# A change to a kernel

A Trainium2 kernel in raw Bass. Each change is traced through the code before it is run; then its result is given, and at the end why.

## The inputs

From the reference program:

~~~python
D_MODEL = 1024
BATCH = 1
SEQ = 1024
DEPTH = 1
HEAD_DIM = 64
BLOCK = 128
WINDOW = 128
A_Q_HEADS = 8
A_KV_HEADS = 2
A_GROUP = A_Q_HEADS // A_KV_HEADS
B_HEADS = 8
N_BRANCHES = 2
ROPE_THETA = 10000.0
RMS_EPS = 1e-6
_ffn_raw = (8 * D_MODEL + 2) // 3
D_FF = ((_ffn_raw + 255) // 256) * 256
A_Q_W = A_Q_HEADS * HEAD_DIM
A_KV_W = A_KV_HEADS * HEAD_DIM
B_W = B_HEADS * HEAD_DIM
GATE_W = N_BRANCHES * D_MODEL
IN_SPLITS = [A_Q_W, A_KV_W, A_KV_W, B_W, B_W, B_W, B_HEADS, GATE_W]
IN_OFFSETS = list(np.cumsum(IN_SPLITS)[:-1])
IN_W = int(sum(IN_SPLITS))
N_ADA = 6
kernel_name = "hybrid_swa_sink_fox_gated_block"
_drawn_inputs = setup_inputs
def setup_inputs(seed: int = 0) -> dict:
    key = jax.random.key(seed)
    ks = jax.random.split(key, 20)
    f32 = jnp.float32
    nrm = lambda k, shape, s: jax.random.normal(k, shape, f32) * s
    x = nrm(ks[0], (BATCH, SEQ, D_MODEL), 1.0)
    c = nrm(ks[1], (BATCH, D_MODEL), 1.0)
    positions = jnp.broadcast_to(jnp.arange(SEQ, dtype=jnp.int32), (BATCH, SEQ))
    w_ada = nrm(ks[2], (DEPTH, D_MODEL, N_ADA * D_MODEL), 0.5 * D_MODEL ** -0.5)
    b_ada = nrm(ks[3], (DEPTH, N_ADA * D_MODEL), 0.01)
    g_pre_mix = 1.0 + nrm(ks[4], (DEPTH, D_MODEL), 0.05)
    g_post_mix = 1.0 + nrm(ks[5], (DEPTH, D_MODEL), 0.05)
    w_in = nrm(ks[6], (DEPTH, D_MODEL, IN_W), D_MODEL ** -0.5)
    b_f = 1.0 + nrm(ks[7], (DEPTH, B_HEADS), 0.1)
    sinks = nrm(ks[8], (DEPTH, A_Q_HEADS), 0.5)
    w_branch_a = nrm(ks[9], (DEPTH, A_Q_W, D_MODEL), A_Q_W ** -0.5)
    w_branch_b = nrm(ks[10], (DEPTH, B_W, D_MODEL), B_W ** -0.5)
    w_out = nrm(ks[11], (DEPTH, D_MODEL, D_MODEL), D_MODEL ** -0.5)
    g_pre_ffn = 1.0 + nrm(ks[12], (DEPTH, D_MODEL), 0.05)
    g_post_ffn = 1.0 + nrm(ks[13], (DEPTH, D_MODEL), 0.05)
    w_ffn_in = nrm(ks[14], (DEPTH, D_MODEL, 2 * D_FF), D_MODEL ** -0.5)
    w_ffn_out = nrm(ks[15], (DEPTH, D_FF, D_MODEL), D_FF ** -0.5)
    return {"x": x, "c": c, "positions": positions, "w_ada": w_ada, "b_ada": b_ada,
            "g_pre_mix": g_pre_mix, "g_post_mix": g_post_mix, "w_in": w_in, "b_f": b_f,
            "sinks": sinks, "w_branch_a": w_branch_a, "w_branch_b": w_branch_b,
            "w_out": w_out, "g_pre_ffn": g_pre_ffn, "g_post_ffn": g_post_ffn,
            "w_ffn_in": w_ffn_in, "w_ffn_out": w_ffn_out}
def setup_inputs(seed=0):
    import zlib
    import numpy as np
    out = dict(_drawn_inputs(seed))
    spreads = {}
    factors = {'b_ada': 3.299, 'b_f': 4.09, 'sinks': 8.0, 'g_post_ffn': 2.702}
    for name, (base, spread) in spreads.items():
        noise = np.random.default_rng([zlib.crc32(name.encode()), seed]).standard_normal(out[name].shape)
        drawn = base * np.exp(spread * noise) if base else spread * noise
        out[name] = __import__('jax').numpy.asarray(drawn.astype(out[name].dtype))
    for name, factor in factors.items():
        out[name] = (out[name] * factor).astype(out[name].dtype)
    return out
~~~

## The kernel

This version passes the check below. Parts that the changes do not touch are left out, as marked.

~~~python
from contextlib import ExitStack
import math
import concourse.bass as bass
from concourse import mybir
F32 = mybir.dt.float32
F32R = mybir.dt.float32r
BF16 = mybir.dt.bfloat16
I32 = mybir.dt.int32
ALU = mybir.AluOpType
ACT = mybir.ActivationFunctionType
P = 128
HALF = 64
NT = 512
EPS = 1e-6
BIG = 3.0e38
# ... lines 16 to 21 left out
def hybrid_layer(nc, x, c, positions, w_ada, b_ada, g_pre_mix, g_post_mix, w_in, b_f, sinks,
                 w_branch_a, w_branch_b, w_out, g_pre_ffn, g_post_ffn, w_ffn_in, w_ffn_out,
                 inv_freq, out):
    S, D = x.shape[1], x.shape[2]
    NTOK = S // P
    KD = D // P
    CH = S // NT
    FT = w_ffn_out.shape[1] // P
    DFF = FT * P
    HD = HALF
    A_Q, A_KV, B_H = sinks.shape[1], 2, b_f.shape[1]
# ... lines 33 to 39 left out
    C_G = C_F + B_H
    VB_W, VA_W = B_H * HD, A_KV * HD
    WV = VB_W + B_H + VA_W
    SM = 1.0 / math.sqrt(HD)
# ... lines 44 to 48 left out
    KB = 1024
    def at(name, off, shape, dt=F32):
        return nc.alloc_sbuf_tensor_at(name, shape, dt, offset=base + off)
    cursor = [0]
    def small(name, shape, dt=F32):
        size = 2 if dt == BF16 else 4
        for n in shape[1:]:
            size *= n
        o = cursor[0]
        cursor[0] += (size + 31) // 32 * 32
        return at(name, o, shape, dt)
    ident = small("ident", [P, P])
    tri = small("tri", [P, P])
    ones = small("ones", [P, P])
    band = small("band", [P, 2 * P])
# ... lines 64 to 66 left out
    adac = small("adac", [P, 48])
    a_mix = small("a_mix", [P, KD])
    a_ffn = small("a_ffn", [P, KD])
    gm_col = small("gm_col", [P, 2 * KD])
    invf = small("invf", [P, 1])
    sgn = small("sgn", [P, 1])
# ... lines 73 to 80 stand in the diff
    z = small("z", [P, NTOK, B_H])
    credit = small("credit", [P, 8])
    scratch = small("scratch", [P, 1])
    ssq_b = small("ssq_b", [P, NTOK])
    var = small("var", [P, 32])
    rms = small("rms", [P, 32])
    rstd = small("rstd", [P, 32])
# ... lines 88 to 90 left out
    R0 = W0 + 24 * KB
    R_SIZE = nc.sbuf_usable_end - base - R0
    assert R_SIZE >= int(128.5 * KB), R_SIZE
    act_hl = [at(f"act_{s}", H0 + i * 32 * KB, [P, KD, S], F32R) for i, s in enumerate(("hi", "lo"))]
    wraw = at("wraw", W0, [P, 2, KD, P])
    w_hl = [at(f"w_{s}", W0 + (1 + i) * 8 * KB, [P, 2, KD, P], F32R) for i, s in enumerate(("hi", "lo"))]
    wada = at("wada", R0, [P, 2, KD, NT])
    posi = at("posi", R0 + 32 * KB, [P, S], I32)
    ang = at("ang", R0 + 32 * KB, [P, S])
    turns = at("turns", R0 + 36 * KB, [P, S])
    wv_hl = [at(f"wv_{s}", R0 + 40 * KB + i * 4 * KD * WV, [P, KD, WV], F32R) for i, s in enumerate(("hi", "lo"))]
    wvraw = at("wvraw", W0, [P, KD, WV])
    XIN = 40 * KB + 8 * KD * WV
    xin = at("xin", R0 + XIN, [P, NTOK, D])
    CS = XIN + 32 * KB
    cs = at("cs", R0 + CS, [P, 2, 2, S])
    htmp = at("htmp", R0 + CS + 8 * KB, [P, 2, NT])
    junk = at("junk", R0 + CS + 12 * KB, [P, D])
    prow = at("prow", H0, [88, P])
    vb_hl = at("vb_hl", R0, [P, NTOK, B_H, 2, HD], F32R)
    va_hl = at("va_hl", R0 + 32 * KB, [P, NTOK, A_KV, 2, HD], F32R)
# ... lines 112 to 117 stand in the diff
    ostage = at("ostage", R0 + 100 * KB, [P, 4, P])
    o_sb = at("o_sb", R0 + 102 * KB, [P, 2, P])
    fg = [at(f"fg{i}", R0 + 103 * KB + 256 * i, [P, NTOK, B_H]) for i in range(7)]
    absz, ez, onep, lnp, corr, nlf, pref = fg
    ncum = at("ncum", R0 + 106 * KB, [B_H, S])
    ob_hl = [at(f"ob_{s}", R0 + 32 * i * KB, [P, KD, S], F32R) for i, s in enumerate(("hi", "lo"))]
    merged = at("merged", R0 + 64 * KB, [P, KD, S])
    sg = at("sg", R0 + 96 * KB, [P, 4, NT])
    adaraw = at("adaraw", R0 + XIN + 24 * KB, [P, 2, KD, P])
    grow = at("grow", R0 + CS, [P, 2, D])
    woraw = at("woraw", R0 + CS + 8 * KB, [P, 2, D])
    xr = at("xr", R0 + 64 * KB, [P, 2, D])
    x1 = at("x1", R0 + 72 * KB, [P, 2, D])
    xn = at("xn", R0 + 80 * KB, [P, 4, D])
    htmp2 = at("htmp2", R0 + 96 * KB, [P, 2, NT])
    junk2 = at("junk2", R0 + 100 * KB, [P, D])
    diag = at("diag", R0 + 96 * KB, [P, 4, P])
    act_ff = at("act_ff", R0, [P, FT, S])
    sl = at("sl", R0 + XIN + 24 * KB, [P, 4, NT])
    w2raw = at("w2raw", R0 + 88 * KB, [P, 2, NT])
    w2_hl = [at(f"w2_{s}", R0 + (92 + 4 * i) * KB, [P, 2, NT], F32R) for i, s in enumerate(("hi", "lo"))]
    ah_hl = [at(f"ah_{s}", H0 + 8 * i * KB, [P, 2, S], F32R) for i, s in enumerate(("hi", "lo"))]
    y0 = at("y0", H0 + 16 * KB, [P, NTOK, NT])
    x1r = at("x1r", H0 + 32 * KB, [P, 4, D])
    fin = at("fin", H0 + 48 * KB, [P, 2, D])
    junk3 = at("junk3", H0 + 56 * KB, [P, D])
    PAIRS = 8
    NU = PAIRS * NTOK * 2
    def parts(u):
        return u // 16, (u % 16) // 2, u % 2
    def width(u):
        p, i, _ = parts(u)
        return P * (min(i + 1, 2) if p < 4 else i + 1)
# ... lines 151 to 156 stand in the diff
        return v[:, 0] if lo else v.rearrange("p a d -> p (a d)")
    p_groups = {}
    o_group = {}
# ... lines 160 to 168 stand in the diff
            for b0 in range(0, nb, 4):
# ... lines 170 to 176 stand in the diff
    for p in range(PAIRS - 1):
# ... lines 178 to 193 stand in the diff
    N_BR = 3 * KD
    N_FF = N_ATT + N_BR
    N_ADA = 4 * KD
    def h_bank(g):
        return g % 4 if g < 2 * KD else 2 + g % 2
    def y_bank(t):
        return (0, 2, 4, 6, 0, 4, 6, 0)[t]
    with ExitStack() as ctx:
        PS = ctx.enter_context(nc.psum_tensor("PS", [P, 8, NT], F32))
        def sem(name):
            return ctx.enter_context(nc.semaphore(name))
# ... lines 205 to 210 left out
        cum_in = [sem("cum_in0"), sem("cum_in1")]
# ... lines 212 to 214 left out
        xt_ready, h_hi, h_tmp, h_lo = sem("xt_ready"), sem("h_hi"), sem("h_tmp"), sem("h_lo")
        ssq_ok, var_ok, rms_ok, xn_ok = sem("ssq_ok"), sem("var_ok"), sem("rms_ok"), sem("xn_ok")
        reduced, tables = sem("reduced"), sem("tables")
        wv_hi_ok, wv_split = sem("wv_hi_ok"), sem("wv_split")
        v_ready, v_hi_ok, v_taken = sem("v_ready"), sem("v_hi_ok"), sem("v_taken")
        absz_ok, ez_ok, onep_ok, lnp_ok, nlf_ok = sem("absz_ok"), sem("ez_ok"), sem("onep_ok"), sem("lnp_ok"), sem("nlf_ok")
        cum_ready, cum_taken, cum_out = sem("cum_ready"), sem("cum_taken"), sem("cum_out")
        w_hi_ok, w_split = sem("w_hi_ok"), sem("w_split")
        proj_ready, proj_hi, proj_taken = sem("proj_ready"), sem("proj_hi"), sem("proj_taken")
        rope_sum, rope_hi, rope_done = sem("rope_sum"), sem("rope_hi"), sem("rope_done")
        s_ready, s_taken, p_ready = sem("s_ready"), sem("s_taken"), sem("p_ready")
        grp_ready, grp_hi, grp_lo = sem("grp_ready"), sem("grp_hi"), sem("grp_lo")
        pv_done, o_taken = sem("pv_done"), sem("o_taken")
        o_out = [sem(f"o_out{i}") for i in range(4)]
        dve_step, pool_step, act_step = sem("dve_step"), sem("pool_step"), sem("act_step")
        ob_in, ob_hi_ok, ob_split = sem("ob_in"), sem("ob_hi_ok"), sem("ob_split")
        g_ready, g_done = sem("g_ready"), sem("g_done")
        br_ready, br_taken, merged_ok = sem("br_ready"), sem("br_taken"), sem("merged_ok")
        wo_in = [sem("wo_in0"), sem("wo_in1")]
        wo_hi_ok, wo_split, m_hi_ok, m_split = sem("wo_hi_ok"), sem("wo_split"), sem("m_hi_ok"), sem("m_split")
        gcol_ok, diag_ok, grow_ready, grow_ok = sem("gcol_ok"), sem("diag_ok"), sem("grow_ready"), sem("grow_ok")
# ... lines 236 to 260 left out
        def _(sp):
            at_row = 0
            for src in (c, b_ada, g_pre_mix, g_post_mix, g_pre_ffn, g_post_ffn):
                n = src.shape[1] // P
                sp.dma_start(prow[at_row:at_row + n, :], src[0].rearrange("(r p) -> r p", p=P)).then_inc(par_in, 16)
# ... lines 266 to 270 left out
            for t in range(4):
                sp.dma_start(xin[:, t, :], x_v[t]).then_inc(x_in[0], 16)
            for k in range(KD):
                sp.dma_start(wvraw[:, k, 0:VB_W + B_H], w_in_v[:, k, C_VB:C_VB + VB_W + B_H]).then_inc(wv_in[k], 16)
                sp.dma_start(wvraw[:, k, VB_W + B_H:WV], w_in_v[:, k, C_VA:C_VA + VA_W]).then_inc(wv_in[k], 16)
            for j in range(4):
                if j >= 2:
                    sp.wait_ge(ada_used, j - 1)
                sp.dma_start(wada[:, j % 2], w_ada_v[:, :, j * NT:(j + 1) * NT]).then_inc(ada_in[j % 2], 16)
            for t in range(4, 8):
                sp.dma_start(xin[:, t, :], x_v[t]).then_inc(x_in[1], 16)
            sp.wait_ge(wv_split, KD)
            for n in range(N_ATT):
# ... lines 284 to 293 left out
                    sp.dma_start(wraw[:, n % 2], w_in_v[:, :, col:col + P]).then_inc(w_in_s[n % 2], UNIT)
                if n > 5 and n % 2 == 0:
                    p = 4 + (n - 5) // 2
                    slot = 1 - p % 2
                    if p == 4:
                        sp.wait_ge(cum_taken, CH)
                        sp.dma_start(ncum_dram, ncum[:, :]).then_inc(cum_out, 16)
                        sp.wait_ge(cum_out, 16)
                        sp.wait_ge(h_lo, 2 * KD)
                    elif p == 5:
                        sp.wait_ge(proj_taken, N_ROPE)
                    else:
                        sp.wait_ge(s_taken, 16 * (p - 1))
                    sp.dma_start(cs[:, slot], ncum_dram[2 * (p - 4):2 * (p - 4) + 2, :].partition_broadcast(P))\
                        .then_inc(cum_in[slot], 16)
            with sp.Fori(1, KD // 2 + 1) as it:
                for mm in range(2):
                    col = it * (2 * P) + (mm - 2) * P
                    for j in range(3):
                        n = N_ATT + 3 * mm + j
                        src = w_in_v[:, :, bass.ds(col + (C_G + j * D), P)] if j < 2 else None
# ... lines 315 to 371 left out
        def _(pool):
            step = [0]
            def link(ins):
                step[0] += 1
                ins.then_inc(pool_step, 1)
                pool.wait_ge(pool_step, step[0])
# ... lines 378 to 413 left out
            def rope_chunk(j):
                n, ch, dst, slot, _ = chunks[j]
                cols = slice(ch * NT, (ch + 1) * NT)
# ... lines 417 to 448 left out
            for t in range(NTOK):
# ... lines 450 to 452 left out
                pool.tensor_scalar(xn[:, t % 4], x1[:, t % 2], rstd[:, 16 + t:17 + t], None, ALU.mult).then_inc(xn_ok, 1)
# ... lines 454 to 470 left out
        def _(act):
            def norm_rows(half):
                act.wait_ge(x_in[half], 64)
                for t in range(4 * half, 4 * half + 4):
                    nc.scalar.activation(junk[:, :], xin[:, t], ACT.Square, accum_out=ssq[:, t:t + 1]).then_inc(ssq_ok, 1)
# ... lines 476 to 479 left out
            def h_hi_part(g, scale, shift):
                act.wait_ge(xt_ready, g + 1)
                k, half = g % KD, g // KD % 2
                nc.scalar.activation(act_hl[0][:, k, half * NT:(half + 1) * NT], PS[:, h_bank(g)], ACT.Identity,
                                     bias=shift[:, k:k + 1], scale=scale[:, k:k + 1]).then_inc(h_hi, 1)
# ... lines 485 to 494 left out
            nc.scalar.activation(cs[:, 0, 0], cs[:, 0, 0], ACT.Sin).then_inc(tables, 1)
            nc.scalar.activation(cs[:, 0, 1], cs[:, 0, 1], ACT.Sin, scale=sgn[:, 0:1]).then_inc(tables, 1)
# ... lines 497 to 500 left out
            v_hi_part(0)
            for t in range(2):
                for g in range(KD + 4 * t, KD + 4 * t + 4):
                    h_hi_part(g, a_mix, adac)
# ... lines 505 to 521 stand in the diff
                    act.wait_ge(pv_done, slot - 3)
                nc.scalar.activation(pt_hl[0][:, slot % 4, 0:n], PS[:, 5 + g % 2, 0:n], ACT.Copy).then_inc(grp_hi, 1)
            def out_tile(tile):
                g = o_group[tile]
                act.wait_ge(grp_ready, g + 1)
                if tile >= 4:
                    act.wait_ge(o_out[tile % 4], 16 * (tile // 4))
                nc.scalar.activation(ostage[:, tile % 4], PS[:, 5 + g % 2, 0:P], ACT.Copy).then_inc(grp_hi, 1)
                return g
            def send_tile(tile):
                act.wait_ge(grp_hi, o_group[tile] + 1)
# ... lines 533 to 549 stand in the diff
                        nc.scalar.activation(dst[0][:, slot, ch * NT:(ch + 1) * NT], PS[:, 0], ACT.Copy).then_inc(proj_hi, 1)
            act.wait_ge(pv_done, np_groups)
            for i in range(4):
                act.wait_ge(o_out[i], 16 * (PAIRS * NTOK // 4))
# ... lines 554 to 568 left out
            def merged_hi(k, half):
                cols = slice(half * NT, (half + 1) * NT)
                nc.scalar.activation(act_hl[0][:, k, cols], merged[:, k, cols], ACT.Copy).then_inc(m_hi_ok, 1)
# ... lines 572 to 579 left out
            for i in range(2):
                for hb in range(2):
                    act.wait_ge(grow_ready, 2 * i + hb + 1)
                    nc.scalar.activation(grow[:, i, hb * NT:(hb + 1) * NT], PS[:, 6 + hb], ACT.Copy).then_inc(grow_ok, 1)
            def y_squares(t):
# ... lines 585 to 590 left out
                nc.scalar.activation(junk2[:, :], PS[:, b:b + 2].rearrange("p a n -> p (a n)"), ACT.Square,
                                     accum_out=ssq[:, 8 + t:9 + t]).then_inc(y_sq, 1)
# ... lines 593 to 634 left out
        def _(dve):
            step = [0]
            def link(ins):
                step[0] += 1
                ins.then_inc(dve_step, 1)
                dve.wait_ge(dve_step, step[0])
# ... lines 641 to 662 left out
            def norm_rows(half):
                cols = slice(4 * half, 4 * half + 4)
                dve.wait_ge(ssq_ok, 4 * half + 4)
                nc.vector.tensor_scalar(var[:, cols], ssq[:, cols], 1.0 / D, EPS, ALU.mult, ALU.add).then_inc(var_ok, 1)
# ... lines 667 to 679 left out
            nc.vector.scalar_tensor_tensor(out=a_mix[:, :], in0=adac[:, KD:2 * KD], scalar=1.0,
                                           in1=pcols[:, 7 * KD:8 * KD], op0=ALU.add, op1=ALU.mult).then_inc(ada_taken, 1)
            dve.wait_ge(ada_taken, 1)
            def h_lo_part(g, scale, shift, tmp):
                k, half = g % KD, g // KD % 2
                dve.wait_ge(h_hi, g + 1)
                nc.vector.tensor_scalar(tmp[:, g % 2], PS[:, h_bank(g)], scale[:, k:k + 1], shift[:, k:k + 1],
                                        ALU.mult, ALU.add).then_inc(h_tmp, 1)
                dve.wait_ge(h_tmp, g + 1)
                cols = slice(half * NT, (half + 1) * NT)
                nc.vector.tensor_tensor(act_hl[1][:, k, cols], tmp[:, g % 2], act_hl[0][:, k, cols].bitcast(F32),
                                        ALU.subtract).then_inc(h_lo, 1)
            def v_lo_part(t):
# ... lines 693 to 696 left out
                nc.vector.tensor_tensor(va_hl[:, t, :, 1, :], PS[:, 7, B_H:B_H + VA_W].rearrange("p (h d) -> p h d", h=A_KV),
                                        va_hl[:, t, :, 0, :].bitcast(F32), ALU.subtract).then_inc(v_taken, 1)
                dve.wait_ge(v_hi_ok, 2 * t + 2)
                nc.vector.tensor_tensor(vb_hl[:, t, :, 1, :], PS[:, 5 + t % 2, 0:VB_W].rearrange("p (h d) -> p h d", h=B_H),
                                        vb_hl[:, t, :, 0, :].bitcast(F32), ALU.subtract).then_inc(v_taken, 1)
            for g in range(KD):
                h_lo_part(g, a_mix, adac, htmp)
            norm_rows(1)
            v_lo_part(0)
            for t in range(2):
# ... lines 707 to 714 stand in the diff
            dve.wait_ge(ez_ok, 1)
            nc.vector.tensor_scalar(onep[:, :, :], ez[:, :, :], 1.0, None, ALU.add).then_inc(onep_ok, 1)
            dve.wait_ge(onep_ok, 1)
            link(nc.vector.scalar_tensor_tensor(out=corr[:, :, :], in0=onep[:, :, :], scalar=-1.0, in1=ez[:, :, :],
                                                op0=ALU.add, op1=ALU.subtract))
            dve.wait_ge(lnp_ok, 1)
            link(nc.vector.tensor_tensor(lnp[:, :, :], lnp[:, :, :], corr[:, :, :], ALU.subtract))
            link(nc.vector.scalar_tensor_tensor(out=nlf[:, :, :], in0=z[:, :, :], scalar=0.0, in1=lnp[:, :, :],
                                                op0=ALU.min, op1=ALU.subtract))
            link(nc.vector.tensor_scalar(nlf[:, :, :], nlf[:, :, :], -1.0, None, ALU.mult))
            link(nc.vector.memset(pref[:, 0], 0.0))
            for t in range(1, NTOK):
                ins = nc.vector.tensor_tensor(pref[:, t], pref[:, t - 1], nlf[:, t - 1], ALU.add)
                if t < NTOK - 1:
# ... lines 729 to 807 stand in the diff
                    .then_inc(ob_split, 1)
            with dve.Fori(0, KD // 2) as it:
                for mm in range(2):
                    for j in range(4):
                        dve.wait_ge(g_done, it * 8 + (4 * mm + j + 5))
                        dve.wait_ge(br_ready, it * 8 + (4 * mm + j + 5))
                        nc.vector.tensor_tensor(sg[:, j], PS[:, BR_BANK[j]], sg[:, j], ALU.mult).then_inc(br_taken, 1)
                    for ch in range(CH):
                        dve.wait_ge(br_taken, it * 8 + (4 * mm + ch + 7))
# ... lines 817 to 819 left out
            def merged_lo(k, half):
                cols = slice(half * NT, (half + 1) * NT)
                dve.wait_ge(m_hi_ok, half * KD + k + 1)
                nc.vector.tensor_tensor(act_hl[1][:, k, cols], merged[:, k, cols], act_hl[0][:, k, cols].bitcast(F32),
                                        ALU.subtract).then_inc(m_split, 1)
# ... lines 825 to 844 left out
            def residual(t):
                b = y_bank(t)
                dve.wait_ge(y_sq, t + 1)
                nc.vector.tensor_scalar(var[:, 8 + t:9 + t], ssq[:, 8 + t:9 + t], 1.0 / D, EPS, ALU.mult, ALU.add).then_inc(y_var, 1)
# ... lines 849 to 855 left out
                nc.vector.scalar_tensor_tensor(out=x1[:, t % 2], in0=PS[:, b:b + 2].rearrange("p a n -> p (a n)"),
                                               scalar=rstd[:, 8 + t:9 + t], in1=grow[:, 0], op0=ALU.mult,
                                               op1=ALU.mult).then_inc(y_taken, 1)
                dve.wait_ge(y_taken, t + 1)
                dve.wait_ge(xr_in[t % 2], 16 * (t // 2 + 1))
                nc.vector.tensor_tensor(x1[:, t % 2], x1[:, t % 2], xr[:, t % 2], ALU.add).then_inc(x1_ok, 1)
                dve.wait_ge(x1_sq, t + 1)
                nc.vector.tensor_scalar(var[:, 16 + t:17 + t], ssq[:, 16 + t:17 + t], 1.0 / D, EPS, ALU.mult, ALU.add).then_inc(x1_var, 1)
                dve.wait_ge(x1_rms, t + 1)
                nc.vector.reciprocal(rstd[:, 16 + t:17 + t], rms[:, 16 + t:17 + t]).then_inc(x1_rstd, 1)
# ... lines 866 to 889 left out
            for t in range(NTOK):
# ... lines 891 to 903 left out
                nc.vector.tensor_tensor(fin[:, t % 2], fin[:, t % 2], x1r[:, t % 4], ALU.add).then_inc(fin_ok, 1)
        @block.tensor
        def _(pe):
# ... lines 907 to 925 left out
            nc.tensor.transpose(PS[:, 5, 0:88], prow[:, :], ident[0:88, 0:88]).then_inc(prow_ready, 1)
# ... lines 927 to 939 left out
            def values(t):
                cols = slice(t * P, (t + 1) * P)
                pe.wait_ge(h_lo, KD * (1 + t // 4))
                if t == 0:
                    pe.wait_ge(wv_split, KD)
                else:
                    pe.wait_ge(v_taken, 2 * t - 1)
                for k in range(KD):
                    ins = product(PS[:, 7, 0:B_H + VA_W], [a[:, k, cols] for a in act_hl],
                                  [w[:, k, VB_W:WV] for w in wv_hl], k == 0, k == KD - 1)
                ins.then_inc(v_ready, 1)
                if t >= 2:
                    pe.wait_ge(v_taken, 2 * t - 2)
                for k in range(KD):
                    ins = product(PS[:, 5 + t % 2], [a[:, k, cols] for a in act_hl],
                                  [w[:, k, 0:VB_W] for w in wv_hl], k == 0, k == KD - 1)
                ins.then_inc(v_ready, 1)
            values(0)
            pe.wait_ge(xn_ok, 2)
            for t in range(2):
# ... lines 960 to 972 stand in the diff
                    ins = nc.tensor.matmul(PS[:, bank], w_hl[a][:, n % 2, k], act_hl[b][:, k, ch * NT:(ch + 1) * NT],
                                           start=(m == 0), stop=(m == 3 * KD - 1))
                if end == 3 * KD:
# ... lines 976 to 986 stand in the diff
            def scores(u):
                p, i, h = parts(u)
                if h == 0 and i % 4 == 0:
                    j = q_chunk[p][i // 4]
                    pe.wait_ge(rope_done if j < N_ROPE else proj_taken, j + 1)
                if u >= 2:
                    pe.wait_ge(s_taken, u - 1)
                else:
                    pe.wait_ge(proj_taken, 2 + 2 * u)
                rows = slice(h * HALF, (h + 1) * HALF)
                q = [a[rows, p % 2, i * P:(i + 1) * P] for a in q_hl]
                slot = 1 if p < 4 else p % 2
                k0, w = first_block(u) * P, width(u)
                for c0 in range(0, w, NT):
                    n = min(NT, w - c0)
                    dst = PS[:, 1 + 2 * (u % 2) + c0 // NT, 0:n]
                    keys = [a[rows, slot, k0 + c0:k0 + c0 + n] for a in k_hl]
                    for t, (a, b) in enumerate(TERMS):
                        ins = nc.tensor.matmul(dst, q[a], keys[b], start=(t == 0), stop=(t == 2))
                        if t == 0 and p >= 4 and c0 + n == w:
                            nc.tensor.matmul(dst[:, n - P:n], identb[:, :], causalb[:, :], start=False, stop=False)
# ... lines 1008 to 1014 stand in the diff
            def transpose_p(u):
                pe.wait_ge(p_ready, u + 1)
                for g, slot, blocks in p_groups[u]:
# ... lines 1018 to 1024 stand in the diff
                if h == 0:
                    if u == 0:
                        pe.wait_ge(v_taken, 2 * NTOK)
                    else:
                        pe.wait_ge(o_taken, u // 2)
                nb = width(u) // P
                for g, slot, blocks in p_groups[u]:
                    pe.wait_ge(grp_lo, slot + 1)
                    for b in blocks:
                        cols = slice((b - blocks[0]) * P, (b - blocks[0] + 1) * P)
                        whole, part = PS[:, 7, h * P:(h + 1) * P], PS[:, 7, h * P:h * P + HALF]
# ... lines 1036 to 1040 left out
                        elif b < nb - 1:
                            nc.tensor.matmul(whole, p_hi, v_both, start=(b == 0), stop=False)
                            ins = nc.tensor.matmul(part, p_lo, v_hi, start=False, stop=False)
                        else:
                            nc.tensor.matmul(part, p_lo, v_hi, start=False, stop=False)
# ... lines 1046 to 1064 stand in the diff
            pe.wait_ge(s_taken, NU)
            pe.wait_ge(o_taken, NU // 2)
            pe.wait_ge(grp_hi, len(group_kind))
            pe.wait_ge(grp_lo, np_groups)
            with pe.Fori(0, KD // 2) as it:
                for mm in range(2):
                    for r in range(3):
# ... lines 1072 to 1084 left out
                        else:
                            pe.wait_ge(ob_split, 8)
                            for j in range(4):
                                ch = j % 2
# ... lines 1089 to 1195 left out
_OUT = ((1, 1024, 1024), "float32")
# ... lines 1197 to 1200 left out
def kernel(**inputs):
# ... lines 1202 to 1207 left out
    def give(name, a):
        arrays[f"in_{name}_dram"] = a
        args.append(nc.dram_tensor(f"in_{name}_dram", a.shape, mb.dt.from_np(a.dtype), kind="ExternalInput").ap())
# ... lines 1211 to 1213 left out
    args.append(nc.dram_tensor("out_0_dram", _OUT[0], mb.dt.from_np(np.dtype(_OUT[1])), kind="ExternalOutput").ap())
    hybrid_layer(nc, *args)
    return run(nc, [arrays], core_ids=[0]).results[0]["out_0_dram"]
~~~

## The check

Each version is built for the chip and then run in the instruction-level simulator with its race detector on. The run must end, and the outputs must be finite and agree with the reference within bounds. A version can fail by a data race, a semaphore race, a deadlock, NaN or inf, wrong values, a read of memory that it has not written, or a refusal by the build. The simulator fills memory that was never written with NaN and refuses most reads of bytes that still belong to an earlier tile.

## Change 1, to the kernel above

~~~diff
--- before.py
+++ after.py
@@ -73,8 +73,8 @@
     bfb = small("bfb", [P, B_H])
     sinkb = small("sinkb", [P, A_Q])
     nsink = small("nsink", [P, A_Q])
-    nmax = small("nmax", [P, 4])
-    den = small("den", [P, 4])
+    nmax = small("nmax", [P, 8])
+    den = small("den", [P, 8])
     rden = small("rden", [P, 2])
     ot = small("ot", [P, 2, HALF])
     ssq = small("ssq", [P, 32])
@@ -112,6 +112,8 @@
     q_hl = [at(f"q_{s}", R0 + (40 + 8 * i) * KB, [P, 2, S], F32R) for i, s in enumerate(("hi", "lo"))]
     k_hl = [at(f"k_{s}", R0 + (56 + 8 * i) * KB, [P, 2, S], F32R) for i, s in enumerate(("hi", "lo"))]
     s_sb = at("s_sb", R0 + 72 * KB, [P, 2, S])
+    s_sb2 = at("s_sb2", R0 + 96 * KB, [P, S])
+    s_sb2_short = at("s_sb2_short", R0 + 110 * KB, [P, 2 * P + 1])
     pt_hl = [at(f"pt_{s}", R0 + (80 + 8 * i) * KB, [P, 4, NT], F32R) for i, s in enumerate(("hi", "lo"))]
     rope_a = at("rope_a", R0 + 96 * KB, [P, NT])
     rope_b = at("rope_b", R0 + 98 * KB, [P, NT])
@@ -151,6 +153,8 @@
     def first_block(u):
         p, i, _ = parts(u)
         return max(i - 1, 0) if p < 4 else 0
+    def scores_slot(u):
+        return s_sb[:, u % 3] if u % 3 < 2 else (s_sb2_short if u < 64 else s_sb2)[:, :]
     def v_of(u, blk, lo):
         p, _, h = parts(u)
         v = va_hl[:, blk, h] if p < 4 else vb_hl[:, blk, 2 * (p - 4) + h]
@@ -160,9 +164,6 @@
     group_kind = []
     np_groups = 0
     for u in range(NU + 2):
-        if u % 2 == 1 and u >= 3:
-            o_group[(u - 3) // 2] = len(group_kind)
-            group_kind.append(("o", (u - 3) // 2))
         if u < NU:
             nb = width(u) // P
             p_groups[u] = []
@@ -170,7 +171,11 @@
                 p_groups[u].append((len(group_kind), np_groups, range(b0, min(b0 + 4, nb))))
                 group_kind.append(("p", np_groups))
                 np_groups += 1
+        if u % 2 == 1 and u >= 3:
+            o_group[(u - 3) // 2] = len(group_kind)
+            group_kind.append(("o", (u - 3) // 2))
     chunks = [(0, 0, k_hl, 1, "rope"), (0, 1, k_hl, 1, "rope"), (1, 0, q_hl, 0, "rope"), (1, 1, q_hl, 0, "rope")]
+    CUM_STEP = 2
     mm_at = {u: [] for u in range(NU)}
     evac_at = {u: [] for u in range(NU)}
     q_chunk = {0: (2, 3)}
@@ -178,16 +183,19 @@
         if p < 3:
             q_chunk[p + 1] = (len(chunks), len(chunks) + 1)
             for ch in range(CH):
-                for s in range(6):
-                    mm_at[16 * p + 8 * ch + s].append((len(chunks), 4 * s, 4 * s + 4))
-                evac_at[16 * p + 8 * ch + 5].append(len(chunks))
+                first = CUM_STEP + CH if p == 0 and ch == 0 else 0
+                per = 8 if first else 5
+                for m0 in range(0, 3 * KD, per):
+                    mm_at[16 * p + 8 * ch + first + m0 // per].append((len(chunks), m0, min(m0 + per, 3 * KD)))
+                for step_, part in ((6 if first else 5, 0), (6, 1), (7, 2)):
+                    evac_at[16 * p + 8 * ch + step_].append((len(chunks), part))
                 chunks.append((p + 2, ch, q_hl, (p + 1) % 2, "rope"))
         else:
             q_chunk[p + 1] = (len(chunks) + 2, len(chunks) + 3)
             for j in range(4):
                 for s in range(3):
                     mm_at[16 * p + 4 * j + s].append((len(chunks), 8 * s, 8 * s + 8))
-                evac_at[16 * p + 4 * j + 2].append(len(chunks))
+                evac_at[16 * p + 4 * j + 2].append((len(chunks), 0))
                 chunks.append((5 + 2 * (p - 3) + j // 2, j % 2, (k_hl, q_hl)[j // 2], (p + 1) % 2, "plain"))
     N_ROPE = 10
     N_ATT = 13
@@ -505,17 +513,14 @@
                 v_hi_part(t + 1)
             for t in range(3, NTOK):
                 v_hi_part(t)
-            act.wait_ge(absz_ok, 1)
-            nc.scalar.activation(ez[:, :, :], absz[:, :, :], ACT.Exp, scale=-1.0).then_inc(ez_ok, 1)
-            act.wait_ge(onep_ok, 1)
-            nc.scalar.activation(lnp[:, :, :], onep[:, :, :], ACT.Ln).then_inc(lnp_ok, 1)
             def exps(u):
                 w = width(u) + (u < 64)
                 act.wait_ge(s_taken, u + 1)
-                if u >= 4:
-                    act.wait_ge(o_taken, (u - 4) // 2 + 1)
-                nc.scalar.activation(s_sb[:, u % 2, 0:w], s_sb[:, u % 2, 0:w], ACT.Exp, bias=nmax[:, u % 4:u % 4 + 1],
-                                     scale=-1.0, accum_out=den[:, u % 4:u % 4 + 1]).then_inc(p_ready, 1)
+                if u >= 8:
+                    act.wait_ge(o_taken, (u - 8) // 2 + 1)
+                probs = scores_slot(u)[:, 0:w]
+                nc.scalar.activation(probs, probs, ACT.Exp, bias=nmax[:, u % 8:u % 8 + 1],
+                                     scale=-1.0, accum_out=den[:, u % 8:u % 8 + 1]).then_inc(p_ready, 1)
             def group_hi(g, slot, n):
                 act.wait_ge(grp_ready, g + 1)
                 if slot >= 4:
@@ -533,17 +538,20 @@
                 p, i = tile // NTOK, tile % NTOK
                 act.dma_start(oT_dram[p, :, i * P:(i + 1) * P], ostage[:, tile % 4]).then_inc(o_out[tile % 4], 16)
             exps(0)
+            act.wait_ge(absz_ok, 1)
+            nc.scalar.activation(ez[:, :, :], absz[:, :, :], ACT.Exp, scale=-1.0).then_inc(ez_ok, 1)
+            act.wait_ge(onep_ok, 1)
+            nc.scalar.activation(lnp[:, :, :], onep[:, :, :], ACT.Ln).then_inc(lnp_ok, 1)
             for u in range(NU + 2):
                 if u + 1 < NU:
                     exps(u + 1)
-                if u % 2 == 1 and u >= 3:
-                    out_tile((u - 3) // 2)
                 if u < NU:
                     for g, slot, blocks in p_groups[u]:
                         group_hi(g, slot, P * len(blocks))
                 if u % 2 == 1 and u >= 3:
+                    out_tile((u - 3) // 2)
                     send_tile((u - 3) // 2)
-                for j in evac_at[u] if u < NU else ():
+                for j, _ in evac_at[u] if u < NU else ():
                     if chunks[j][4] == "plain":
                         _, ch, dst, slot, _ = chunks[j]
                         act.wait_ge(proj_ready, j + 1)
@@ -707,8 +715,66 @@
                 for g in range(KD + 4 * t, KD + 4 * t + 4):
                     h_lo_part(g, a_mix, adac, htmp)
                 v_lo_part(t + 1)
+            def rope_products(j, bank, part):
+                ch = chunks[j][1]
+                cols = slice(ch * NT, (ch + 1) * NT)
+                if part == 0:
+                    dve.wait_ge(proj_ready, j + 1)
+                    if j == 0:
+                        dve.wait_ge(tables, 2)
+                    else:
+                        dve.wait_ge(rope_done, j)
+                    nc.vector.tensor_tensor(rope_a[:, :], PS[:, bank], cs[:, 0, 0, cols], ALU.mult)
+                for quad in ((0,), (1, 2), (3,))[part]:
+                    o, i = 32 * quad, 32 * (quad ^ 1)
+                    ins = nc.vector.tensor_tensor(rope_b[o:o + 32, :], PS[i:i + 32, bank], cs[i:i + 32, 0, 1, cols], ALU.mult)
+                if part == 2:
+                    ins.then_inc(proj_taken, 1)
             for t in range(3, NTOK):
+                if t >= 4:
+                    for part in range(3):
+                        rope_products(t - 4, t - 4, part)
                 v_lo_part(t)
+            def max_and_scale(u):
+                p, i, h = parts(u)
+                w = width(u)
+                dve.wait_ge(s_ready, u + 1)
+                if u >= 3:
+                    dve.wait_ge(grp_ready, p_groups[u - 3][-1][0] + 1)
+                if u == 64:
+                    dve.wait_ge(rope_done, N_ROPE)
+                src = PS[:, 1 + 2 * (u % 2):3 + 2 * (u % 2)].rearrange("p a n -> p (a n)")[:, 0:w]
+                if p < 4:
+                    sink = nsink[:, p + 4 * h:p + 4 * h + 1]
+                    bias, least = band[:, 2 * P - w:2 * P], sink
+                    nc.vector.tensor_copy(scores_slot(u)[:, w:w + 1], sink)
+                else:
+                    slot = 1 - p % 2
+                    if i == 0 and h == 0:
+                        dve.wait_ge(cum_in[slot], 16 * ((p - 4) // 2 + 1))
+                    bias, least = cs[:, slot, h, 0:w], BIG
+                nc.vector.tensor_tensor_reduce(out=scores_slot(u)[:, 0:w], in0=src, in1=bias, scale=-SM, scalar=least,
+                                               op0=ALU.add, op1=ALU.min, accum_out=nmax[:, u % 8:u % 8 + 1])\
+                    .then_inc(s_taken, 1)
+            def group_lo(g, slot, n):
+                dve.wait_ge(grp_hi, g + 1)
+                nc.vector.tensor_tensor(pt_hl[1][:, slot % 4, 0:n], PS[:, 5 + g % 2, 0:n],
+                                        pt_hl[0][:, slot % 4, 0:n].bitcast(F32), ALU.subtract).then_inc(grp_lo, 1)
+            def normalise(tile):
+                u = 2 * tile
+                link(nc.vector.reciprocal(rden[:, :], den[:, u % 8:u % 8 + 2]))
+                dve.wait_ge(pv_done, p_groups[u + 1][-1][1] + 1)
+                for h in range(2):
+                    link(nc.vector.tensor_scalar(ot[:, h], PS[:, 7, h * P + HALF:(h + 1) * P], rden[:, h:h + 1], None, ALU.mult))
+                if tile >= 2:
+                    dve.wait_ge(grp_ready, o_group[tile - 2] + 1)
+                for h in range(2):
+                    ins = nc.vector.scalar_tensor_tensor(out=o_sb[:, tile % 2, h * HALF:(h + 1) * HALF],
+                                                         in0=PS[:, 7, h * P:h * P + HALF], scalar=rden[:, h:h + 1],
+                                                         in1=ot[:, h], op0=ALU.mult, op1=ALU.add)
+                ins.then_inc(o_taken, 1)
+            max_and_scale(0)
+            max_and_scale(1)
             dve.wait_ge(v_taken, 2 * NTOK)
             nc.vector.scalar_tensor_tensor(out=absz[:, :, :], in0=z[:, :, :], scalar=-1.0, in1=z[:, :, :],
                                            op0=ALU.mult, op1=ALU.max).then_inc(absz_ok, 1)
@@ -729,79 +795,28 @@
                     link(ins)
                 else:
                     ins.then_inc(nlf_ok, 1)
-            for cc in range(CH):
-                dve.wait_ge(cum_ready, cc + 1)
-                nc.vector.tensor_scalar(ncum[:, cc * NT:(cc + 1) * NT], PS[0:B_H, 5 + cc, :], 1.0 / SM, None, ALU.mult)\
-                    .then_inc(cum_taken, 1)
-            def rope_products(j, bank):
-                ch = chunks[j][1]
-                cols = slice(ch * NT, (ch + 1) * NT)
-                dve.wait_ge(proj_ready, j + 1)
-                if j == 0:
-                    dve.wait_ge(tables, 2)
-                else:
-                    dve.wait_ge(rope_done, j)
-                nc.vector.tensor_tensor(rope_a[:, :], PS[:, bank], cs[:, 0, 0, cols], ALU.mult)
-                for quad in range(4):
-                    o, i = 32 * quad, 32 * (quad ^ 1)
-                    ins = nc.vector.tensor_tensor(rope_b[o:o + 32, :], PS[i:i + 32, bank], cs[i:i + 32, 0, 1, cols], ALU.mult)
-                ins.then_inc(proj_taken, 1)
-            for j in range(4):
-                rope_products(j, j)
-            def max_and_scale(u):
-                p, i, h = parts(u)
-                w = width(u)
-                dve.wait_ge(s_ready, u + 1)
-                if u >= 2:
-                    dve.wait_ge(grp_ready, p_groups[u - 2][-1][0] + 1)
-                src = PS[:, 1 + 2 * (u % 2):3 + 2 * (u % 2)].rearrange("p a n -> p (a n)")[:, 0:w]
-                if p < 4:
-                    sink = nsink[:, p + 4 * h:p + 4 * h + 1]
-                    bias, least = band[:, 2 * P - w:2 * P], sink
-                    nc.vector.tensor_copy(s_sb[:, u % 2, w:w + 1], sink)
-                else:
-                    slot = 1 - p % 2
-                    if i == 0 and h == 0:
-                        dve.wait_ge(cum_in[slot], 16 * ((p - 4) // 2 + 1))
-                    bias, least = cs[:, slot, h, 0:w], BIG
-                nc.vector.tensor_tensor_reduce(out=s_sb[:, u % 2, 0:w], in0=src, in1=bias, scale=-SM, scalar=least,
-                                               op0=ALU.add, op1=ALU.min, accum_out=nmax[:, u % 4:u % 4 + 1])\
-                    .then_inc(s_taken, 1)
-            def group_lo(g, slot, n):
-                dve.wait_ge(grp_hi, g + 1)
-                nc.vector.tensor_tensor(pt_hl[1][:, slot % 4, 0:n], PS[:, 5 + g % 2, 0:n],
-                                        pt_hl[0][:, slot % 4, 0:n].bitcast(F32), ALU.subtract).then_inc(grp_lo, 1)
-            def normalise(tile):
-                u = 2 * tile
-                link(nc.vector.reciprocal(rden[:, :], den[:, u % 4:u % 4 + 2]))
-                dve.wait_ge(pv_done, p_groups[u + 1][-1][1] + 1)
-                for h in range(2):
-                    link(nc.vector.tensor_scalar(ot[:, h], PS[:, 7, h * P + HALF:(h + 1) * P], rden[:, h:h + 1], None, ALU.mult))
-                if tile >= 2:
-                    dve.wait_ge(grp_ready, o_group[tile - 2] + 1)
-                for h in range(2):
-                    ins = nc.vector.scalar_tensor_tensor(out=o_sb[:, tile % 2, h * HALF:(h + 1) * HALF],
-                                                         in0=PS[:, 7, h * P:h * P + HALF], scalar=rden[:, h:h + 1],
-                                                         in1=ot[:, h], op0=ALU.mult, op1=ALU.add)
-                ins.then_inc(o_taken, 1)
-            max_and_scale(0)
-            for u in range(NU + 1):
-                if u + 1 < NU:
-                    max_and_scale(u + 1)
+            for u in range(NU + 2):
+                if u >= 3 and u % 2 == 1:
+                    normalise((u - 3) // 2)
+                if u + 2 < NU:
+                    max_and_scale(u + 2)
                 if u < NU:
                     for g, slot, blocks in p_groups[u]:
                         group_lo(g, slot, P * len(blocks))
-                for j in evac_at[u] if u < NU else ():
+                if CUM_STEP <= u < CUM_STEP + CH:
+                    cc = u - CUM_STEP
+                    dve.wait_ge(cum_ready, cc + 1)
+                    nc.vector.tensor_scalar(ncum[:, cc * NT:(cc + 1) * NT], PS[0:B_H, 0, :], 1.0 / SM, None, ALU.mult)\
+                        .then_inc(cum_taken, 1)
+                for j, part in evac_at[u] if u < NU else ():
                     _, ch, dst, slot, kind = chunks[j]
                     cols = slice(ch * NT, (ch + 1) * NT)
                     if kind == "rope":
-                        rope_products(j, 0)
+                        rope_products(j, 0, part)
                     else:
                         dve.wait_ge(proj_hi, j - N_ROPE + 1)
                         nc.vector.tensor_tensor(dst[1][:, slot, cols], PS[:, 0], dst[0][:, slot, cols].bitcast(F32),
                                                 ALU.subtract).then_inc(proj_taken, 1)
-                if u >= 2 and u % 2 == 0:
-                    normalise((u - 2) // 2)
             for p in range(8):
                 dve.wait_ge(ob_hi_ok, p + 1)
                 nc.vector.tensor_tensor(ob_hl[1][:, p], merged[:, p], ob_hl[0][:, p].bitcast(F32), ALU.subtract)\
@@ -960,13 +975,15 @@
                 for g in range(KD + 4 * t, KD + 4 * t + 4):
                     transpose_group(g, xin[:, 4:8])
                 values(t + 1)
-            for t in range(3, NTOK):
-                values(t)
             def project(j, first, end, bank):
                 n, ch = chunks[j][:2]
                 if first == 0:
                     pe.wait_ge(w_split, n + 1)
-                    if j >= 4:
+                    if j == 4:
+                        pe.wait_ge(cum_taken, CH)
+                    if j == 0:
+                        pe.wait_ge(h_lo, 2 * KD)
+                    elif j >= 4:
                         pe.wait_ge(proj_taken, j)
                 for m in range(first, end):
                     k, (a, b) = m // 3, TERMS[m % 3]
@@ -976,11 +993,16 @@
                     ins.then_inc(proj_ready, 1)
             for j in range(4):
                 project(j, 0, 3 * KD, j)
-            pe.wait_ge(nlf_ok, 1)
-            for cc in range(CH):
+            for t in range(3, NTOK):
+                values(t)
+            def cumulate(cc):
+                if cc == 0:
+                    pe.wait_ge(nlf_ok, 1)
+                else:
+                    pe.wait_ge(cum_taken, cc)
                 for tt in range(4):
                     t = 4 * cc + tt
-                    dst = PS[0:B_H, 5 + cc, tt * P:(tt + 1) * P]
+                    dst = PS[0:B_H, 0, tt * P:(tt + 1) * P]
                     nc.tensor.matmul(dst, nlf[:, t], tri[:, :], start=True, stop=False)
                     ins = nc.tensor.matmul(dst, pref[:, t], ones[:, :], start=False, stop=True)
                 ins.then_inc(cum_ready, 1)
@@ -1008,7 +1030,7 @@
                 ins.then_inc(s_ready, 1)
             def free_bank(g):
                 if g < 2:
-                    pe.wait_ge(cum_taken, CH)
+                    pe.wait_ge(v_taken, 2 * NTOK)
                 else:
                     kind, n = group_kind[g - 2]
                     pe.wait_ge(*((grp_lo, n + 1) if kind == "p" else (grp_hi, g - 1)))
@@ -1018,7 +1040,7 @@
                     free_bank(g)
                     for b in blocks:
                         ins = nc.tensor.transpose(PS[:, 5 + g % 2, (b - blocks[0]) * P:(b - blocks[0] + 1) * P],
-                                                  s_sb[:, u % 2, b * P:(b + 1) * P], ident[:, :])
+                                                  scores_slot(u)[:, b * P:(b + 1) * P], ident[:, :])
                     ins.then_inc(grp_ready, 1)
             def times_v(u):
                 p, i, h = parts(u)
@@ -1046,19 +1068,22 @@
                             ins = nc.tensor.matmul(whole, p_hi, v_both, start=False, stop=True)
                     ins.then_inc(pv_done, 1)
             scores(0)
+            scores(1)
             for u in range(NU + 2):
-                if u + 1 < NU:
-                    scores(u + 1)
+                if u + 2 < NU:
+                    scores(u + 2)
+                if u < NU:
+                    transpose_p(u)
+                    if CUM_STEP <= u < CUM_STEP + CH:
+                        cumulate(u - CUM_STEP)
+                    for j, first, end in mm_at[u]:
+                        project(j, first, end, 0)
                 if u % 2 == 1 and u >= 3:
                     tile = (u - 3) // 2
                     g = o_group[tile]
                     pe.wait_ge(o_taken, tile + 1)
                     free_bank(g)
                     nc.tensor.transpose(PS[:, 5 + g % 2, 0:P], o_sb[:, tile % 2], ident[:, :]).then_inc(grp_ready, 1)
-                if u < NU:
-                    transpose_p(u)
-                    for j, first, end in mm_at[u]:
-                        project(j, first, end, 0)
                 if 1 <= u <= NU:
                     times_v(u - 1)
             pe.wait_ge(proj_taken, len(chunks))
~~~

### Trace

1. Hunks, in order.
   - `nmax` and `den` grow from 4 to 8 columns.
   - `s_sb2` (R0+96 KB) and `s_sb2_short` (R0+110 KB) are added, and `scores_slot(u)` rotates three buffers.
   - The "o" group is now numbered after the "p" groups.
   - Chunk 4 starts at u=4, and `evac_at` entries become `(j, part)`.
   - ACT: the `ez`/`lnp` work moves behind `exps(0)`, `exps` uses `u % 8`, and `out_tile` moves after `group_hi`.
   - DVE: `rope_products` for j=0..3 is interleaved with `v_lo_part(4..7)`. Scores run two ahead, the `ncum` evacuation is in the loop on bank 0, and `normalise` comes first.
   - PE: `project(0..3)` now precedes `values(3..7)`. `cumulate` uses bank 0, `free_bank` waits on `v_taken`, and scores run two ahead.

2. Small columns. `exps(u)` for u>=8 waits `o_taken >= (u-8)//2+1`. For u=8 that is 1, so tile 0 has read den 0 and 1. `nmax[:, u % 8]` at u=8 is rewritten after `grp_ready` of unit 5, whose transposes follow `p_ready` 6, so exps(0) has read it. This closes. Growth is 32 bytes.

3. New score buffers. `s_sb2_short` holds 257 fp32, 1028 bytes, R0+110 KB to about 111.004 KB. `ncum` ends at 110 KB. With WV = 512+8+128 = 648, `8*KD*WV` is 41472 bytes = 40.5 KB, so XIN = 80.5 KB and CS = 112.5 KB. `cs` is not touched. `xin` (80.5 to 112.5 KB) is overlaid, but DVE reaches unit 2 only after all its `h_lo` parts, which follow the x transposes. `s_sb2` (96 to 100 KB) overlays `rope_a` and `rope_b`; its first use is u=65, after `rope_done >= 10` at u=64. Closed.

4. Rotation. Unit 3 reuses unit 0's buffer after `grp_ready >= p_groups[0][-1][0]+1`, so unit 0's transposes are complete. At u=64 the buffer was last used by unit 61, whose groups are waited for. A last trip, u=127, waits for unit 124. Closed.

5. Bank 0. At loop u=2 `cumulate(0)` writes PS[0:8, 0]. Had DVE finished rope chunk 0 there? `scores(1)` waits `proj_taken >= 4`, so yes. `cumulate(1)` waits `cum_taken >= 1`. `project(4, 0, ...)` starts at mm_at[4] and waits `cum_taken >= 2`, which DVE posts at its u=3. Chunk 4 covers products 0-8, 8-16, 16-24 at u=4,5,6, with evacuation parts at 6,6,7. The next chunk starts at u=8 and waits `proj_taken >= 5`. Closed.

6. Banks 5 and 6. Groups 0 and 1 wait `v_taken >= 16`, after the value rows in 5 and 6 are read. Later groups wait for group g-2 by `grp_lo` or `grp_hi`. For tile 0, DVE u=3 normalises before `max_and_scale(5)`. It needs `pv_done` for unit 1, from `times_v(1)` at PE u=2, which needs `grp_lo` from DVE u=1. No cycle. The PE's `o_taken >= 1` at u=3 is met by DVE's first act of u=3.

7. PE prologue. `project(0)` now waits `h_lo >= 16`; banks 0 to 3 held the h groups, and that wait frees them. `values(3)` waits `v_taken >= 5`, from `v_lo_part(2)`. Those banks are sound. What SBUF does the early rope work write while values still run?

8. Addresses. `wv_hl` is two pieces of `4*KD*WV` = 20736 bytes (20.25 KB) from R0+40 KB: hi 40 to 60.25, lo 60.25 to 80.5. `k_hl` starts at R0+56 KB, hi 56 to 64, lo 64 to 72. Chunk 0 is `(0, 0, k_hl, 1, "rope")`: slot 1, ch 0, so hi bytes 60 to 62 KB and lo bytes 68 to 70 KB. Both lie on the value weights. Chunks 2 and 3 go to `q_hl` slot 0, hi 40 to 44 KB, also on the weights.

9. Old order. DVE issued all `v_lo_part(t)` to t=7 before `rope_products(0)`, so `proj_taken` 1 came after every value product had finished. PE also ran all `values` before `project(0)`. Both orders are removed.

10. New order on DVE: `v_lo_part(3)`, `rope_products(0)`, `v_lo_part(4)`, `rope_products(1)`, `v_lo_part(5)`, and so on. `rope_products(0)` needs `proj_ready >= 1` and `tables >= 2`, both independent of `values(4)` onward. It posts `proj_taken` 1, and the Pool side can then combine and write chunk 0. PE's `values(5)` waits only `v_taken >= 9`, the first half of `v_lo_part(4)`; it then reads `w[:, k, ...]` for every k of both `wv_hl` pieces. No printed wait orders those reads against the Pool writes.

11. Could a wait in the left-out lines of `rope_chunk` save this? `rope_products(1)` has `dve.wait_ge(rope_done, 1)`. It stands before `v_lo_part(5)`, which alone raises `v_taken` to 11, which `values(6)` waits for. So chunk 0 must be finished before `values(6)` may begin. `rope_done` stands for finished K and Q, since `scores` waits on it to read `k_hl`. A hidden wait for all values would therefore be a cycle, and any shorter wait still leaves `values(6)` and `values(7)` reading overwritten weights.

12. Do the overwritten bytes get read? `wv_hi` byte 60 to 60.25 KB is k=7's tail, and `wv_lo` from 60.25 KB is k=0 onward. `values(6)` reads k=0..7 of both, so yes. `values(5)`'s reads and chunk 0's writes are on different engines with nothing between them. The Trainium skill's architecture overview says engines run in parallel and meet only through semaphores.

13. Weighing. The rotation, columns and banks hold. The fault is chunk 0's write over `wv_hl` while values still read it: unordered for `values(5)`, and ordered but corrupting for `values(6)`. The race detector should meet the unordered pair before any output is compared. A deadlock would need an unseen wait. The forecast is a data race, with wrong values behind it.

Verdict before the run: it fails with a data race (chance of passing: 4 in 100).

### Result

The version failed with a data race.

~~~text
RaceCondition: Single-core race (core 0)
WRITE(k_hi_98) without proper synchronization with prior op READ(wv_hi_86) which is PE instruction #505, but this WRITE is only synchronized with PE instructions through #481.
Prior Instruction I-5474 :  PE Matmult out=[dt.float32@PS_set+3584:[[4096, 128], [1, 136]]] in=[dt.float32r@wv_hi_86_set+5048:[[5184, 128], [1, 136]], dt.float32r@act_lo_78_set+7680:[[8192, 128], [1, 128]]] start_tensor_calc=False stop_tensor_calc=True tile_size=(128, 128) tile_position=(0, 0)  update:S[v_ready]++1
Current Instruction I-595 :  PL TensorCopy wait:S[rope_sum]>=1 out=[dt.float32r@k_hi_98_set+1024:[[2048, 128], [1, 512]]] in=[dt.float32@rope_a_105_set:[[512, 128], [1, 512]]]  update:S[rope_hi]++1
~~~

## Why change 1 failed

Another version passed the same check. Against the failing version (the hunks that bear on the fault; 10 others are left out):

~~~diff
--- before.py
+++ after.py
@@ -98,11 +98,10 @@
     posi = at("posi", R0 + 32 * KB, [P, S], I32)
     ang = at("ang", R0 + 32 * KB, [P, S])
     turns = at("turns", R0 + 36 * KB, [P, S])
-    wv_hl = [at(f"wv_{s}", R0 + 40 * KB + i * 4 * KD * WV, [P, KD, WV], F32R) for i, s in enumerate(("hi", "lo"))]
+    wv_hl = [at(f"wv_{s}", R0 + 72 * KB + i * 4 * KD * WV, [P, KD, WV], F32R) for i, s in enumerate(("hi", "lo"))]
     wvraw = at("wvraw", W0, [P, KD, WV])
-    XIN = 40 * KB + 8 * KD * WV
-    xin = at("xin", R0 + XIN, [P, NTOK, D])
-    CS = XIN + 32 * KB
+    xin = at("xin", R0 + 40 * KB, [P, NTOK, D])
+    CS = 72 * KB + 8 * KD * WV
     cs = at("cs", R0 + CS, [P, 2, 2, S])
     htmp = at("htmp", R0 + CS + 8 * KB, [P, 2, NT])
     junk = at("junk", R0 + CS + 12 * KB, [P, D])
@@ -113,10 +112,9 @@
     k_hl = [at(f"k_{s}", R0 + (56 + 8 * i) * KB, [P, 2, S], F32R) for i, s in enumerate(("hi", "lo"))]
     s_sb = at("s_sb", R0 + 72 * KB, [P, 2, S])
     s_sb2 = at("s_sb2", R0 + 96 * KB, [P, S])
-    s_sb2_short = at("s_sb2_short", R0 + 110 * KB, [P, 2 * P + 1])
     pt_hl = [at(f"pt_{s}", R0 + (80 + 8 * i) * KB, [P, 4, NT], F32R) for i, s in enumerate(("hi", "lo"))]
-    rope_a = at("rope_a", R0 + 96 * KB, [P, NT])
-    rope_b = at("rope_b", R0 + 98 * KB, [P, NT])
+    rope_a = at("rope_a", R0 + CS + 8 * KB, [P, NT])
+    rope_b = at("rope_b", R0 + CS + 10 * KB, [P, NT])
     ostage = at("ostage", R0 + 100 * KB, [P, 4, P])
     o_sb = at("o_sb", R0 + 102 * KB, [P, 2, P])
     fg = [at(f"fg{i}", R0 + 103 * KB + 256 * i, [P, NTOK, B_H]) for i in range(7)]
~~~

The message's read has bank offset 3584 = 7 × 512. Its weight offset is 5048 = 7 × 648 + 512, and its activation offset 7680 = 7 × 1024 + 512. That is `values(4)`, first product, k=7.

In bytes it covers R0+61152 to 61696. Chunk 0 writes `k_hi` slot 1 from R0+56 KB+4096 = R0+61440, so 256 bytes are shared.

The change put `project(0..3)` before `values(3..7)` on PE, and `rope_products(0)` before `v_lo_part(4)` on DVE. `proj_taken` 1 then follows only `v_lo_part(3)`, while `values(4)` starts on `v_taken` 7. The Pool copy, which waits `rope_sum`, is ordered with PE only through #481. That is 24 instructions before #505, likely the end of `values(3)`.

The deciding rule, shared bytes with no semaphore path, comes from the message and the code.

The repair puts `wv_hl` at R0+72 KB (72 to 112.5 KB) and `xin` at 40 to 72 KB, so K and Q land on `xin`, whose transposes precede `project(0)`. `rope_a` and `rope_b` move to `CS + 8 * KB` and `CS + 10 * KB`, off the new weights. This cures the overlap.

A chip would be harmed too: `values(6)` starts only after `rope_done` 1 and reads replaced weights. The architecture page says engines meet only through semaphores. Not run on a chip.

The trace in hindsight. The forecast was right. Steps 8 to 10 decided it: the byte map and the lost order.

Step 2 is false in "Growth is 32 bytes": `small` rounds 16 and 32 bytes both to 32, so growth is 0.

Steps 10 and 13 name `values(5)` as the unordered reader. It is one, but they omit `values(4)`, the reader in the message, which waits only `v_taken` 7.

Step 11 reasoned about left-out lines of `rope_chunk`. The result settles that no hidden wait covers `values(4)`.

The second fault named, `values(6)` reading overwritten weights, is absent from the passing version, where the bytes are disjoint.

To carry over. When projections are moved ahead of work that still reads weights from an overlaid SBUF region, compute the byte ranges of the projection's destination and of those weights, and find the wait that orders each remaining reader before the write.
